# A change to a kernel

A Trainium2 kernel in raw Bass. Each change is traced through the code before it is run; then its result is given, and at the end why.

## The inputs

From the reference program:

~~~python
D_MODEL = 1024
BATCH = 1
SEQ = 256
DEPTH = 2
N_MIXERS = 2
N_A = (DEPTH + 1) // 2
N_B = DEPTH // 2
LRU_WIDTH = D_MODEL
N_LRU_BLOCKS = 4
LRU_BLOCK = LRU_WIDTH // N_LRU_BLOCKS
CONV_WIDTH = 4
LRU_C = 8.0
A_MIN = 0.9
A_MAX = 0.999
HEAD_DIM = 64
N_HEADS = D_MODEL // HEAD_DIM
Q_BLOCK = 128
D_FF = int(math.ceil(8 * D_MODEL / 3 / 256)) * 256
RMS_EPS = 1e-6
DEPTH_2 = 1
MOBA_HEADS = 8
MOBA_HEAD_DIM = 64
MOBA_BLOCK = 256
MOBA_TOPK = 3
MOBA_Q_CHUNK = 64
DIFF_HEADS = 4
DIFF_HEAD_DIM = 64
ATTN_Q_BLOCK = 128
ROPE_THETA = 10000.0
N_GROUPS = 4
EXPERTS_PER_GROUP = 8
N_EXPERTS = N_GROUPS * EXPERTS_PER_GROUP
EXPERT_TOPK = 2
D_EXPERT = 512
NORM_EPS = 1e-6
NEG_INF = -1e30
MOBA_WIDTH = MOBA_HEADS * MOBA_HEAD_DIM
DIFF_QK_WIDTH = DIFF_HEADS * 2 * DIFF_HEAD_DIM
DIFF_V_WIDTH = DIFF_HEADS * 2 * DIFF_HEAD_DIM
_SEGMENTS = (MOBA_WIDTH, MOBA_WIDTH, MOBA_WIDTH, DIFF_QK_WIDTH, DIFF_QK_WIDTH, DIFF_V_WIDTH, D_MODEL, D_MODEL)
IN_WIDTH = sum(_SEGMENTS)
def setup_inputs(seed=0):
    out = dict(first_inputs(seed))
    for name, value in second_inputs(seed + 1).items():
        if name != "x":
            out[name + "_2"] = value
    return out
def setup_inputs(seed=0):
    import zlib
    import numpy as np
    out = dict(_drawn_inputs(seed))
    spreads = {}
    factors = {'lru_gate_b': 8.0,
     'b_ada_2': 3.224,
     'norm1_g_2': 8.0,
     'lambda_q1_2': 8.0,
     'lambda_k1_2': 8.0,
     'lambda_k2_2': 8.0,
     'diff_subln_g_2': 8.0,
     'norm2_g_2': 5.242,
     'b_group_2': 7.684,
     'b_expert_2': 8.0,
     'final_g_2': 2.949}
    for name, (base, spread) in spreads.items():
        noise = np.random.default_rng([zlib.crc32(name.encode()), seed]).standard_normal(out[name].shape)
        drawn = base * np.exp(spread * noise) if base else spread * noise
        out[name] = jnp.asarray(drawn.astype(out[name].dtype))
    for name, factor in factors.items():
        out[name] = (out[name] * factor).astype(out[name].dtype)
    return out
~~~

## The kernel

This version passes the check below. Parts that the changes do not touch are left out, as marked.

~~~python
from contextlib import ExitStack
import numpy as np
import concourse.bass as bass
from concourse import mybir
F32 = mybir.dt.float32
F32R = mybir.dt.float32r
I32 = mybir.dt.int32
ALU = mybir.AluOpType
ACT = mybir.ActivationFunctionType
AX_X = mybir.AxisListType.X
P = 128
SEQ = 256
D = 1024
KC = D // P
TC = SEQ // P
D_FF = 2816
FFN_COLS = 256
FFN_STEPS = D_FF // FFN_COLS
HEADS = 16
HD = 64
N_EXP, N_GRP, GRP = 32, 4, 8
D_EXP = 512
EC = D_EXP // P
SLOTS = 2 * SEQ
SC = SLOTS // P
WIN = 64
SLOT_PAD = SLOTS + WIN
EPS = 1e-6
SCALE = HD ** -0.5
NEG = -1e30
LAM_INIT = 0.2
HALF = KC // 2
C_ID, C_AFTER, C_BEFORE, C_ONES, C_ROT, C_STICK, C_NEG = 0, 128, 256, 384, 512, 640, 1024
C_IOTA = 1408
N_CONST = C_IOTA + GRP
R_MIX, R_FFN, R_BIN, R_CW, R_CB, R_GB, R_LAM, R_BOUT, R_FIN1, N_ROWS_A = 0, 16, 32, 48, 80, 88, 104, 112, 120, 128
R_N1, R_N2, R_FIN, R_ADA, R_SUB, R_C, N_ROWS_B = 0, 8, 16, 24, 72, 73, 81
UNITS = ([f"rec{i}" for i in range(2)] + [f"gb{i}" for i in range(2)] + ["gates"] + [f"lo{i}" for i in range(2)]
# ... lines 39 to 42 left out
UNIT = 4096
FFN_UNIT = 6144
RING_A = 3 * UNIT
MATRIX = 4096
PART_PAIRS = ((0, 0), (1, 0), (0, 1))
UNIT_NO = {n: i for i, n in enumerate(UNITS)}
TILES = ([f"rec{i}" for i in range(4)] + [f"gb{i}" for i in range(4)] + [f"gate{n}_{g}" for n in range(4) for g in range(2)]
# ... lines 50 to 54 left out
TILE_NO = {n: i for i, n in enumerate(TILES)}
SUMMED = [n for n in UNITS if n[:2] in ("lo", "wo") or n[:3] in ("ffn", "out")]
LAST_TILE = {"rec0": "rec1", "rec1": "rec3", "gb0": "gb1", "gb1": "gb3", "gates": "gate3_1", "q0": "q1", "q1": "q3", "k0": "k1",
             "k1": "k3", "v0": "v1", "v1": "v3", "qm": "qm1", "km": "km1", "vm": "vm1", "qd": "qd1", "kd": "kd1", "vd": "vd1",
             "gm0": "gm1", "gm1": "gm3", "gd0": "gd1", "gd1": "gd3", "pm": "ym3", "pd": "yd3"}
def summed_by(name):
    return SUMMED.index(name) + 1
# ... lines 62 to 69 left out
    before = []
# ... lines 71 to 74 left out
def program(nc, a, out):
    places, unit_before = ring_places()
    with ExitStack() as ctx:
        def sb(name, shape, dt=F32):
            return ctx.enter_context(nc.sbuf_tensor(name, shape, dt))
        def sem(name):
            return ctx.enter_context(nc.semaphore(name))
# ... lines 82 to 85 left out
        with nc.sbuf_tensor("big_parts", [P, 2048 + 9728], F32R) as big_parts:
# ... lines 87 to 96 left out
        ps = ctx.enter_context(nc.psum_tensor("ps", [P, 8, 512], F32))
        ident = cst[:, C_ID:C_ID + P]
        after = cst[:, C_AFTER:C_AFTER + P]
        before = cst[:, C_BEFORE:C_BEFORE + P]
# ... lines 101 to 105 left out
        def flat(lo, n):
            return big[:, lo:lo + n]
        def fm(lo, k=KC):
            return flat(lo, k * SEQ).rearrange("p (k t) -> p k t", k=k)
        hT = fm(0)
        WORK = 2048
# ... lines 112 to 130 left out
        TMP = WORK + 8192
# ... lines 132 to 144 left out
        comb = flat(10752, 1024).rearrange("p (c s) -> p c s", c=TC)
        xw = ring_a[:, 2 * UNIT:2 * UNIT + KC * WIN].rearrange("p (k s) -> p k s", k=KC)
        hidE = ring_a[0:WIN, 2 * UNIT + 512:2 * UNIT + 1024]
        yE = [ring_a[0:WIN, 2 * UNIT + 1024 + 512 * h:2 * UNIT + 1536 + 512 * h] for h in range(2)]
        hidT = [big_parts[:, KC * SLOT_PAD + i * EC * WIN:KC * SLOT_PAD + (i + 1) * EC * WIN].rearrange("p (k s) -> p k s", k=EC) for i in range(2)]
        xp = [big_parts[:, 10752 + i * KC * WIN:10752 + (i + 1) * KC * WIN].rearrange("p (k s) -> p k s", k=KC) for i in range(2)]
        ystok = flat(5120, SC * D).rearrange("p (s f) -> p s f", s=SC)
        otok = flat(2048, 2048).rearrange("p (c f) -> p c f", c=TC)
        w_route = flat(WORK + 9728 - KC * 36, KC * 36).rearrange("p (k n) -> p k n", k=KC)
        def col(row, table=0):
            i = row + (N_ROWS_A if table else 0)
            return cols[:, i:i + 1]
# ... lines 157 to 186 left out
            sem(n) for n in ("osq_done", "osum_done", "oms_done", "oroot_done", "on_ready"))
        merged_ready = sem("merged_ready")
        logit_done, gexp_done, gmax_done, e2_done, m2_ready, mask_ready, pos_done = (
            sem(n) for n in ("logit_done", "gexp_done", "gmax_done", "e2_done", "m2_ready", "mask_ready", "pos_done"))
        htok_pe, htok_ev, pick_ready, comb_ready, gather_pe, gather_ev, combT_pe, combT_ev = (
            sem(n) for n in ("htok_pe", "htok_ev", "pick_ready", "comb_ready", "gather_pe", "gather_ev", "combT_pe", "combT_ev"))
        info_ready = sem("info_ready")
        g_loaded = [sem(f"g_loaded{i}") for i in range(2)]
        u_loaded, d_loaded = sem("u_loaded"), sem("d_loaded")
        g_used = sem("g_used")
        u_hi, u_lo, d_hi, d_lo = ([sem(f"{n}{h}") for h in range(2)] for n in ("u_hi", "u_lo", "d_hi", "d_lo"))
        xw_ready, xp_ready = sem("xw_ready"), sem("xp_ready")
        gu_done, silu_done, hid_done, hidT_pe, hidT_hi, hidT_lo, down_done, y_ev = (
            [sem(f"{n}{h}") for h in range(2)] for n in ("gu_done", "silu_done", "hid_done", "hidT_pe", "hidT_hi", "hidT_lo", "down_done", "y_ev"))
        ywin_pe, win_evac = sem("ywin_pe"), sem("win_evac")
        yt_pe, yt_act, yt_dve, y2_done, fin_pe, fin_ev, stored = (
            sem(n) for n in ("yt_pe", "yt_act", "yt_dve", "y2_done", "fin_pe", "fin_ev", "stored"))
        def unit_view(name):
            at, _ = places[UNIT_NO[name]]
            v = ring_a[:, at:at + UNIT]
            if name == "gates":
                return v.rearrange("p (g n c d) -> p g n c d", g=2, n=4, c=2)
            if name[:2] in ("lo", "wo", "pm", "pd") or name[:3] == "out":
                return v.rearrange("p (k f) -> p k f", k=4)
            return v.rearrange("p (k f) -> p k f", k=KC)
        def ffn_views(slot):
            v = ring_a[:, slot * FFN_UNIT:(slot + 1) * FFN_UNIT]
            return (v[:, 0:2048].rearrange("p (k f) -> p k f", k=KC), v[:, 2048:4096].rearrange("p (k f) -> p k f", k=KC),
                    v[:, 4096:6144].rearrange("p (k f) -> p k f", k=2))
        def unit_source(name):
            def columns(w, c):
                return w[:, c * 512:(c + 1) * 512].rearrange("(k p) n -> p k n", p=P)
            def krows(w, c):
                return w[c * 512:(c + 1) * 512, :].rearrange("(k p) n -> p k n", p=P)
# ... lines 221 to 243 left out
        def wait_unit(eng, name):
            s, n = load_count[name]
            eng.wait_ge(a_loaded[s], 16 * n)
        def wait_used(eng, name):
            if name in SUMMED:
                eng.wait_ge(unit_summed, summed_by(name))
            else:
                eng.wait_ge(tile_done, TILE_NO[LAST_TILE[name]] + 1)
        def wait_tile(eng, name):
            eng.wait_ge(tile_done, TILE_NO[name] + 1)
        def wait_evac(eng, name):
            t = TILE_NO[name]
            eng.wait_ge(evac[t % 4], t // 4 + 1)
        def bank(name):
            return ps[:, TILE_NO[name] % 4, :]
        def evac_sem(name):
            return evac[TILE_NO[name] % 4]
        def kf(v, k):
            return v.rearrange("p (k f) -> p k f", k=k)
        g_place = [kf(ring_b[:, i * MATRIX:(i + 1) * MATRIX], KC) for i in range(2)]
        u_place, d_place = kf(ring_a[:, 0:MATRIX], KC), kf(ring_a[:, MATRIX:2 * MATRIX], EC)
        u_part = [kf(parts[:, i * MATRIX:(i + 1) * MATRIX], KC) for i in range(2)]
        d_part = [kf(parts[:, (2 + i) * MATRIX:(3 + i) * MATRIX], EC) for i in range(2)]
        def window(buf, start, w):
            at = nc.s_assert_within(start + w * WIN, 0, SLOTS, skip_runtime_bounds_check_because="w * WIN is less than the expert's slots, which end by SLOTS, or w is 0")
            return buf[:, bass.ds(at, WIN)] if len(buf.shape) == 2 else buf[:, :, bass.ds(at, WIN)]
        def load_matrix(eng, dst, w, e, done):
            eng.dma_start(dst, a[w][0, bass.ds(e, 1)].rearrange("e (k p) f -> p (e k) f", p=P)).then_inc(done, 16)
# ... lines 272 to 288 left out
            def load_ffn(layer, i, slot, gu_free=None, dn_free=None):
                g, u, dn = ffn_views(slot)
                if gu_free is not None:
                    sp.wait_ge(ffn_gu, gu_free)
                w_in, w_out = a["ffn_w_in"][layer], a["ffn_w_out"][layer]
                sp.dma_start(g, w_in[:, bass.ds(i * FFN_COLS, FFN_COLS)].rearrange("(k p) n -> p k n", p=P)).then_inc(fi_loaded[slot], 16)
                sp.dma_start(u, w_in[:, bass.ds(i * FFN_COLS + D_FF, FFN_COLS)].rearrange("(k p) n -> p k n", p=P)).then_inc(fi_loaded[slot], 16)
                if dn_free is not None:
                    sp.wait_ge(unit_summed, dn_free)
                sp.dma_start(dn, w_out[bass.ds(i * FFN_COLS, FFN_COLS), :].rearrange("(k p) n -> p k n", p=P)).then_inc(fo_loaded[slot], 16)
            def load_ffn_layer(layer):
                base = summed_by(f"ffn{layer}_0")
                for i in range(2):
                    wait_used(sp, unit_before[UNIT_NO[f"ffn{layer}_{i}"]])
                    load_ffn(layer, i, i)
                gu = layer * FFN_STEPS + 1
                with sp.Fori(0, (FFN_STEPS - 3) // 2) as j:
                    for i in range(2):
                        load_ffn(layer, 2 * j + 2 + i, i, 2 * j + gu + i, 2 * j + base + i)
                load_ffn(layer, FFN_STEPS - 1, 0, gu + FFN_STEPS - 3, base + FFN_STEPS - 3)
# ... lines 309 to 323 left out
            def load_after(e, s):
                sp.wait_ge(u_lo[1], e + 1)
                load_matrix(sp, u_place, "w_up_2", e + 1, u_loaded)
                sp.wait_ge(d_lo[1], e + 1)
                load_matrix(sp, d_place, "w_down_2", e + 1, d_loaded)
                if s is not None:
                    sp.wait_ge(g_used, e + 1)
                    load_matrix(sp, g_place[s], "w_gate_2", e + 2, g_loaded[s])
# ... lines 332 to 339 left out
        def _(pool):
# ... lines 341 to 356 left out
            ]
            pool.dma_start(cst[:], a["constants"]).then_inc(const_in, 16)
            for dst, r, src in rows:
                pool.dma_start(dst[r:r + src.shape[0], :], src).then_inc(rows_in, 16)
            pool.dma_start(bias36[:, 0:N_GRP], a["b_group_2"].to_broadcast([P, N_GRP])).then_inc(lam_in, 16)
            pool.dma_start(bias36[:, N_GRP:], a["b_expert_2"].to_broadcast([P, N_EXP])).then_inc(lam_in, 16)
            for i, n in enumerate(("lambda_q1_2", "lambda_k1_2", "lambda_q2_2", "lambda_k2_2")):
                pool.dma_start(small[:, i * HD:(i + 1) * HD], a[n].to_broadcast([P, HD])).then_inc(lam_in, 16)
            for u in range(12):
                if u >= 2:
                    pool.wait_ge(ada_used, u - 1)
                dst = ring_b[:, (u % 2) * UNIT:(u % 2 + 1) * UNIT].rearrange("p (k f) -> p k f", k=KC)
                pool.dma_start(dst, a["w_ada_2"][0][:, u * 512:(u + 1) * 512].rearrange("(k p) n -> p k n", p=P)).then_inc(ada_loaded[u % 2], 16)
            for h in range(HEADS):
                pool.wait_ge(w_exp, h + 1)
                nc.gpsimd.tensor_tensor(sk_e[h % 2], sk_e[h % 2], stick, ALU.mult).then_inc(w_done, 1)
            pool.wait_ge(x_ready, 7)
            pool.dma_start(w_route[:, :, 0:N_GRP], a["w_group_2"][0].rearrange("(k p) n -> p k n", p=P)).then_inc(route_in, 16)
            pool.dma_start(w_route[:, :, N_GRP:], a["w_expert_2"][0].rearrange("(k p) n -> p k n", p=P)).then_inc(route_in, 16)
            pool.dma_start(slot_no, a["slot_numbers"]).then_inc(slotno_in, 16)
            pool.wait_ge(gather_ev, KC + 1)
            pool.wait_ge(combT_ev, 2)
            pool.wait_ge(info_ready, 1)
            with pool.Fori(0, N_EXP) as e:
                start = pool.value_load(info[0:1, bass.ds(e, 1)], min_val=0, max_val=SLOTS)
                n_win = pool.value_load(info[0:1, bass.ds(e + N_EXP, 1)], min_val=1, max_val=SEQ // WIN)
                first = pool.value_load(info[0:1, bass.ds(e + 2 * N_EXP, 1)], min_val=0, max_val=N_EXP + SLOTS // WIN)
                with pool.Fori(0, n_win) as w:
                    pool.wait_ge(gu_done[1], first + w + 1)
                    nc.gpsimd.tensor_copy(xw, window(xs, start, w)).then_inc(xw_ready, 1)
                    nc.gpsimd.tensor_copy(xp[0], window(xs, start, w))
                    pool.drain()
                    nc.gpsimd.tensor_tensor(xp[1], xw, xp[0].bitcast(F32), ALU.subtract).then_inc(xp_ready, 1)
        @block.scalar
        def _(act):
            n_chain = [0]
            def link(ins):
                n_chain[0] += 1
                ins.then_inc(act_ch, 1)
                act.wait_ge(act_ch, n_chain[0])
            def norm_square(n):
                act.wait_ge(x_ready, n + 1)
                nc.scalar.activation(hT, xT[:], ACT.Square).then_inc(sq_done, 1)
            def norm_root(n):
                act.wait_ge(ms_done, n + 1)
                nc.scalar.activation(rstd[:], rstd[:], ACT.Sqrt).then_inc(root_done, 1)
            def norm_shift(n, shift):
                for k in range(KC):
                    act.wait_ge(h_part, KC * (n - 5) + k + 1)
                    ins = nc.scalar.activation(hT[:, k], hT[:, k], ACT.Identity, bias=ada[:, shift + k:shift + k + 1])
                ins.then_inc(h_ready, 1)
            def copy_pair(name, dst, func=ACT.Copy):
                wait_tile(act, name)
                nc.scalar.activation(dst, bank(name), func).then_inc(evac_sem(name), 1)
            lam = cols[:, R_LAM:R_LAM + 8]
            act.wait_ge(setup_ev, 2)
            nc.scalar.activation(small[:, 256:264], cols[:, N_ROWS_A + R_C:N_ROWS_A + R_C + 8], ACT.Silu).then_inc(mod_ready, 1)
            link(nc.scalar.activation(small[:, 272:280], lam, ACT.Abs))
            link(nc.scalar.activation(small[:, 272:280], small[:, 272:280], ACT.Exp, scale=-1.0))
# ... lines 416 to 431 left out
            for n in range(4):
                for g in range(2):
                    name = f"gate{n}_{g}"
                    wait_tile(act, name)
                    for d in range(2):
# ... lines 437 to 448 left out
            for hf in range(2):
                act.wait_ge(ratio_done, hf + 1)
                half = tb[:, HALF * hf:HALF * hf + HALF]
                nc.scalar.activation(half, half, ACT.Sqrt, scale=2.0).then_inc(mult_done, 1)
            def ffn(layer):
                def silu(slot, step):
                    act.wait_ge(ffn_gu, step + 1)
                    nc.scalar.activation(hid[:, slot], ps[:, 2 * slot, :], ACT.Silu).then_inc(ffn_silu, 1)
                base = layer * FFN_STEPS
                silu(0, base)
                for s in range(1, 3):
                    silu(s % 2, base + s)
                with act.Fori(0, (FFN_STEPS - 3) // 2) as j:
                    silu(1, 2 * j + base + 3)
                    silu(0, 2 * j + base + 4)
# ... lines 464 to 473 left out
            def soft(h):
                b = h % 2
                act.wait_ge(z_done, h + 1)
                if h >= 2:
                    act.wait_ge(o_done, h - 1)
                link(nc.scalar.activation(sk_e[b], ps[:, b, 0:384], ACT.Abs, scale=SCALE))
                link(nc.scalar.activation(sk_e[b], sk_e[b], ACT.Exp, scale=-1.0))
                nc.scalar.activation(sk_e[b], sk_e[b], ACT.Ln, bias=1.0).then_inc(soft_done, 1)
            def weights(h):
                act.wait_ge(arg_done, h + 1)
                nc.scalar.activation(sk_e[h % 2], sk_t[h % 2], ACT.Exp).then_inc(w_exp, 1)
            def o_copy(c):
                act.wait_ge(o_done, 2 * c + 2)
                nc.scalar.activation(hT[:, c], ps[:, 4 + c % 2, 0:256], ACT.Copy).then_inc(o_evac, 1)
# ... lines 488 to 517 left out
            def expo(s):
                act.wait_ge(s_max, s + 1)
                p, m, t = pbuf[s % 2], 304 + 4 * (s % 2), 312 + 4 * (s % 2)
                nc.scalar.activation(p[:, 0:128], p[:, 0:128], ACT.Exp, bias=small[:, m:m + 1], accum_out=small[:, t:t + 1])
                nc.scalar.activation(p[:, 128:384], p[:, 128:384], ACT.Exp, bias=small[:, m + 1:m + 2],
                                     accum_out=small[:, t + 1:t + 2]).then_inc(p_exp, 1)
            def pt_copy(u):
                act.wait_ge(t_done, u + 1)
                if u >= 2:
                    act.wait_ge(av_done, u - 1)
                nc.scalar.activation(ptb[u % 2], ps[:, 6, 0:384], ACT.Copy).then_inc(pt_evac, 1)
            def av_copy(u):
                act.wait_ge(av_done, u + 1)
                dst = qm[:, u // 2] if u < 8 else qd[:, u - 8]
                nc.scalar.activation(dst, ps[:, 7, 0:256], ACT.Copy).then_inc(av_evac, 1)
            def gate(name, dst):
                wait_tile(act, name)
                nc.scalar.activation(dst, bank(name), ACT.Sigmoid).then_inc(evac_sem(name), 1)
            expo(0)
            for u in range(12):
# ... lines 538 to 543 left out
                if u < 8 and u % 2 == 1:
                    gate(f"gm{u // 2}", gm[:, u - 1:u + 1])
                if u >= 8:
                    gate(f"gd{u - 8}", gd[:, 2 * u - 16:2 * u - 14])
                if u >= 8 or u % 2 == 1:
                    av_copy(u)
# ... lines 550 to 572 left out
            act.wait_ge(info_ready, 1)
            def expert(e):
                n_win = act.value_load(info[0:1, bass.ds(e + N_EXP, 1)], min_val=1, max_val=SEQ // WIN)
                first = act.value_load(info[0:1, bass.ds(e + 2 * N_EXP, 1)], min_val=0, max_val=N_EXP + SLOTS // WIN)
                act.wait_ge(u_loaded, 16 * e + 16)
                for h in range(2):
                    cols_h = slice(h * 256, (h + 1) * 256)
                    nc.scalar.activation(u_part[0][:, :, cols_h], u_place[:, :, cols_h], ACT.Copy).then_inc(u_hi[h], 1)
                act.wait_ge(d_loaded, 16 * e + 16)
                for h in range(2):
                    nc.scalar.activation(d_part[0][:, 2 * h:2 * h + 2], d_place[:, 2 * h:2 * h + 2], ACT.Copy).then_inc(d_hi[h], 1)
                with act.Fori(0, n_win) as w:
                    for h in range(2):
                        act.wait_ge(gu_done[h], first + w + 1 + h)
                        nc.scalar.activation(hidE[:, h * 256:(h + 1) * 256], ps[0:WIN, h, 0:256], ACT.Silu).then_inc(silu_done[h], 1)
                    act.wait_ge(down_done[0], first + w + 1)
                    nc.scalar.activation(yE[0], ps[0:WIN, 4, :], ACT.Copy).then_inc(y_ev[0], 1)
                act.wait_ge(gu_done[1], first + n_win + 1)
                act.sem_inc(g_used, 1)
                act.wait_ge(down_done[1], first + n_win)
            with act.Fori(0, N_EXP) as e:
                expert(e)
            for q in range(0, 8, 2):
                act.wait_ge(yt_pe, q + 1)
                nc.scalar.activation(ystok[:, q // 2, 0:512], ps[:, q, :], ACT.Copy).then_inc(yt_act, 1)
            norm_square(7)
            norm_root(7)
            for q in range(4):
                act.wait_ge(fin_pe, q + 1)
                nc.scalar.activation(otok[:, q // 2, (q % 2) * 512:(q % 2 + 1) * 512], ps[:, q, :], ACT.Copy).then_inc(fin_ev, 1)
        @block.vector
        def _(dve):
            n_chain = [0]
            def link(ins):
                n_chain[0] += 1
                ins.then_inc(dve_ch, 1)
                dve.wait_ge(dve_ch, n_chain[0])
            def norm_scale(n, gains, last=None, dst=hT):
                dve.wait_ge(sum_done, n + 1)
                nc.vector.tensor_scalar(rstd[:], ps[:, 7, 0:SEQ], 1.0 / D, EPS, ALU.mult, ALU.add).then_inc(ms_done, 1)
                dve.wait_ge(root_done, n + 1)
                link(nc.vector.reciprocal(rstd[:], rstd[:]))
                for k in range(KC):
                    ins = nc.vector.scalar_tensor_tensor(out=dst[:, k], in0=xT[:, k], scalar=gains(k), in1=rstd[:], op0=ALU.mult, op1=ALU.mult)
                    if last is None:
                        ins.then_inc(h_part, 1)
                if last is not None:
                    ins.then_inc(last, 1)
# ... lines 621 to 650 left out
            for hf in range(2):
                hs = slice(HALF * hf, HALF * hf + HALF)
                wait_evac(dve, f"gate{2 * hf}_1")
                wait_evac(dve, f"gate{2 * hf + 1}_1")
                dve.wait_ge(conv_done, 2)
                link(nc.vector.tensor_tensor(ib[:, hs], ib[:, hs], cv[:, hs], ALU.mult))
# ... lines 657 to 676 left out
            def add_residual(last):
                wait_used(dve, last)
                for b in range(4):
                    ins = nc.vector.tensor_tensor(xT[:, 2 * b:2 * b + 2], ps[:, 4 + b, :].rearrange("p (k t) -> p k t", k=2), xT[:, 2 * b:2 * b + 2], ALU.add)
                ins.then_inc(x_ready, 1)
            def ffn(layer):
                def gate_up(slot, step):
                    dve.wait_ge(ffn_silu, step + 1)
                    nc.vector.tensor_tensor(hid[:, slot], hid[:, slot], ps[:, 2 * slot + 1, :], ALU.mult).then_inc(ffn_hid, 1)
                base = layer * FFN_STEPS
                for s in range(3):
                    gate_up(s % 2, base + s)
                with dve.Fori(0, (FFN_STEPS - 3) // 2) as j:
                    gate_up(1, 2 * j + base + 3)
                    gate_up(0, 2 * j + base + 4)
# ... lines 692 to 714 left out
            def soft_mask(h):
                b = h % 2
                dve.wait_ge(soft_done, h + 1)
                if h >= 2:
                    dve.wait_ge(suf_done, h - 1)
                    dve.wait_ge(w_exp, h - 1)
                link(nc.vector.tensor_scalar(sk_p[b], ps[:, b, 0:384], SCALE, 0.0, ALU.mult, ALU.max))
                link(nc.vector.tensor_tensor(sk_p[b], sk_p[b], sk_e[b], ALU.add))
                link(nc.vector.scalar_tensor_tensor(out=sk_t[b], in0=ps[:, b, 0:384], scalar=SCALE, in1=sk_p[b], op0=ALU.mult, op1=ALU.subtract))
                nc.vector.tensor_tensor(sk_p[b], sk_p[b], stick, ALU.mult).then_inc(spm_done, 1)
            def argument(h):
                b = h % 2
                dve.wait_ge(suf_done, h + 1)
                nc.vector.tensor_tensor(sk_t[b], sk_t[b], ps[:, 2 + b, 0:384], ALU.subtract).then_inc(arg_done, 1)
# ... lines 729 to 765 left out
            def masked_max(s):
                b = s % 2
                p, m = pbuf[b], 304 + 4 * b
                dve.wait_ge(s_done, s + 1)
                if 2 <= s < 10:
                    dve.wait_ge(t_done, s - 1)
                elif s >= 10:
                    dve.wait_ge(t_done, (s - 8) // 2 + 8)
                link(nc.vector.scalar_tensor_tensor(out=p, in0=ps[:, 4 + b, 0:384], scalar=SCALE, in1=negm, op0=ALU.mult, op1=ALU.add))
                nc.vector.reduce_max(small[:, m:m + 1], p[:, 0:128], AX_X)
                link(nc.vector.reduce_max(small[:, m + 1:m + 2], p[:, 128:384], AX_X))
                nc.vector.tensor_scalar(small[:, m:m + 2], small[:, m:m + 2], -1.0, None, ALU.mult).then_inc(s_max, 1)
            def norm_head(u):
                b = u % 2
                dve.wait_ge(p_exp, u + 1)
                r = 312 + 4 * b
                link(nc.vector.reciprocal(small[:, r + 2:r + 4], small[:, r:r + 2]))
                p = pbuf[b]
                nc.vector.tensor_scalar(p[:, 0:128], p[:, 0:128], small[:, r + 2:r + 3], None, ALU.mult)
                nc.vector.tensor_scalar(p[:, 128:384], p[:, 128:384], small[:, r + 3:r + 4], None, ALU.mult).then_inc(p_norm, 1)
            def norm_diff(u):
                dve.wait_ge(p_exp, 8 + 2 * (u - 8) + 2)
                nc.vector.reciprocal(small[:, 314:316], small[:, 312:314])
                link(nc.vector.reciprocal(small[:, 318:320], small[:, 316:318]))
                link(nc.vector.tensor_scalar(small[:, 318:320], small[:, 318:320], small[:, 302:303], None, ALU.mult))
                nc.vector.tensor_scalar(pbuf[1][:, 0:128], pbuf[1][:, 0:128], small[:, 318:319], None, ALU.mult)
                link(nc.vector.tensor_scalar(pbuf[1][:, 128:384], pbuf[1][:, 128:384], small[:, 319:320], None, ALU.mult))
                for q, (lo, hi) in enumerate(((0, 128), (128, 384))):
                    ins = nc.vector.scalar_tensor_tensor(out=pbuf[0][:, lo:hi], in0=pbuf[0][:, lo:hi], scalar=small[:, 314 + q:315 + q],
                                                         in1=pbuf[1][:, lo:hi], op0=ALU.mult, op1=ALU.subtract)
                ins.then_inc(p_norm, 1)
# ... lines 797 to 807 left out
            link(nc.vector.tensor_scalar(flat(0, 1024), ps[:, 4:6, :].rearrange("p b n -> p (b n)"), 1.0 / P, EPS, ALU.mult, ALU.add))
            nc.vector.nop().then_inc(oms_done, 1)
            dve.wait_ge(oroot_done, 1)
            link(nc.vector.reciprocal(flat(0, 1024), flat(0, 1024)))
# ... lines 812 to 827 left out
            def gated_residual(at, bank0):
                for k in range(KC):
                    ins = nc.vector.scalar_tensor_tensor(out=xT[:, k], in0=ps[:, bank0 + k // 2, (k % 2) * 256:(k % 2 + 1) * 256],
                                                         scalar=ada[:, at + k:at + k + 1], in1=xT[:, k], op0=ALU.mult, op1=ALU.add)
                ins.then_inc(x_ready, 1)
# ... lines 833 to 836 left out
            def sm(lo, n=1):
                return small[:, lo:lo + n]
            def both(f):
                for c in range(TC):
                    ins = f(c)
                link(ins)
            V = nc.vector
# ... lines 844 to 849 left out
            def first_max(src, n, top, dst, tmp):
                both(lambda c: V.tensor_scalar(sm(dst(c), n), sm(src(c), n), sm(top(c)), -64.0, ALU.is_equal, ALU.mult))
                both(lambda c: V.tensor_tensor(sm(dst(c), n), sm(dst(c), n), iota8[:, 0:n], ALU.add))
                both(lambda c: V.tensor_reduce(sm(tmp + c), sm(dst(c), n), AX_X, ALU.min))
                both(lambda c: V.tensor_scalar(sm(dst(c), n), sm(dst(c), n), sm(tmp + c), None, ALU.is_equal))
# ... lines 855 to 881 left out
            START = 0
# ... lines 883 to 891 left out
            for c in range(TC):
                link(V.tensor_scalar(pick_t, slot_no, sm(384 + c), None, ALU.is_equal))
                link(V.scalar_tensor_tensor(out=pick[:, c], in0=slot_no, scalar=sm(386 + c), in1=pick_t, op0=ALU.is_equal, op1=ALU.add))
            V.nop().then_inc(pick_ready, 1)
            for c in range(TC):
                link(V.tensor_scalar(pick_t, slot_no, sm(384 + c), sm(154 + c), ALU.is_equal, ALU.mult))
                link(V.tensor_scalar(comb[:, c], slot_no, sm(386 + c), sm(156 + c), ALU.is_equal, ALU.mult))
                link(V.tensor_tensor(comb[:, c], comb[:, c], pick_t, ALU.add))
            V.nop().then_inc(comb_ready, 1)
            link(V.tensor_scalar(sm(96, 32), sm(32, 32), float(WIN), 1.0, ALU.is_gt, ALU.add))
            for w in range(2, SEQ // WIN):
# ... lines 903 to 909 left out
            link(V.memset(xs[:, :, SLOTS:], 0.0))
            V.nop().then_inc(gather_ev, 1)
            dve.wait_ge(info_ready, 1)
            dve.wait_ge(combT_ev, 2)
            V.nop().then_inc(win_evac, 1)
            def expert(e):
                start = dve.value_load(info[0:1, bass.ds(e, 1)], min_val=0, max_val=SLOTS)
                n_win = dve.value_load(info[0:1, bass.ds(e + N_EXP, 1)], min_val=1, max_val=SEQ // WIN)
                first = dve.value_load(info[0:1, bass.ds(e + 2 * N_EXP, 1)], min_val=0, max_val=N_EXP + SLOTS // WIN)
                for h in range(2):
                    cols_h = slice(h * 256, (h + 1) * 256)
                    dve.wait_ge(u_hi[h], e + 1)
                    V.tensor_tensor(u_part[1][:, :, cols_h], u_place[:, :, cols_h], u_part[0][:, :, cols_h].bitcast(F32), ALU.subtract).then_inc(u_lo[h], 1)
                for h in range(2):
                    k2 = slice(2 * h, 2 * h + 2)
                    dve.wait_ge(d_hi[h], e + 1)
                    V.tensor_tensor(d_part[1][:, k2], d_place[:, k2], d_part[0][:, k2].bitcast(F32), ALU.subtract).then_inc(d_lo[h], 1)
                with dve.Fori(0, n_win) as w:
                    for h in range(2):
                        dve.wait_ge(silu_done[h], first + w + 1)
                        half = hidE[:, h * 256:(h + 1) * 256]
                        V.tensor_tensor(half, half, ps[0:WIN, h, 256:512], ALU.mult).then_inc(hid_done[h], 1)
                        dve.wait_ge(hidT_pe[h], first + w + 1)
                        turned = ps[:, 2 + h, 0:2 * WIN].rearrange("p (k s) -> p k s", k=2)
                        V.tensor_copy(hidT[0][:, 2 * h:2 * h + 2], turned).then_inc(hidT_hi[h], 1)
                        dve.wait_ge(hidT_hi[h], first + w + 1)
                        V.tensor_tensor(hidT[1][:, 2 * h:2 * h + 2], turned, hidT[0][:, 2 * h:2 * h + 2].bitcast(F32), ALU.subtract).then_inc(hidT_lo[h], 1)
                    dve.wait_ge(down_done[1], first + w + 1)
                    V.tensor_copy(yE[1], ps[0:WIN, 5, :]).then_inc(y_ev[1], 1)
                    dve.wait_ge(ywin_pe, first + w + 1)
                    V.tensor_copy(window(ys, start, w).rearrange("p (b k) s -> p b k s", b=2),
                                  ps[:, 6:8, 0:HALF * WIN].rearrange("p b (k s) -> p b k s", k=HALF)).then_inc(win_evac, 1)
            with dve.Fori(0, N_EXP) as e:
                expert(e)
            for q in range(1, 8, 2):
                dve.wait_ge(yt_pe, q + 1)
# ... lines 946 to 948 left out
            norm_scale(7, lambda k: col(R_FIN + k, 1), h_ready)
        @block.tensor
        def _(pe):
            mm = nc.tensor.matmul
            def norm_sums(n):
                pe.wait_ge(sq_done, n + 1)
                for k in range(KC):
                    ins = mm(ps[:, 7, 0:SEQ], ones, hT[:, k], start=(k == 0), stop=(k == KC - 1))
                ins.then_inc(sum_done, 1)
            def start_tile(name):
                t = TILE_NO[name]
                if t >= 4:
                    pe.wait_ge(evac[t % 4], t // 4)
                return bank(name)
            def product_pair(name, w, m, kn, rhs):
                b = start_tile(name)
                for d in range(2):
                    for k in range(kn):
                        ins = mm(b[:, d * 256:(d + 1) * 256], w[:, k, (m + d) * P:(m + d + 1) * P], rhs[:, k], start=(k == 0), stop=(k == kn - 1))
                ins.then_inc(tile_done, 1)
            def token_major(name, w, x, c):
                b = start_tile(name)
                for k in range(KC):
                    ins = mm(b, x[:, k, c * P:(c + 1) * P], w[:, k], start=(k == 0), stop=(k == KC - 1))
                ins.then_inc(tile_done, 1)
            def accumulate(w, kn, k_first, rhs, first, last):
                for k in range(kn):
                    r = rhs(k_first + k)
                    for f in range(KC):
                        ins = mm(ps[:, 4 + f // 2, (f % 2) * 256:(f % 2 + 1) * 256], w[:, k, f * P:(f + 1) * P], r,
                                 start=(first and k == 0 and f % 2 == 0), stop=(last and k == kn - 1), skip_group_check=True)
                return ins
            pe.wait_ge(const_in, 16)
            pe.wait_ge(xtok_in, 16)
            for q in range(4):
                for d in range(2):
                    for c in range(TC):
                        ins = nc.tensor.transpose(ps[:, q, d * 256 + c * P:d * 256 + (c + 1) * P], xtok[:, c, (2 * q + d) * P:(2 * q + d + 1) * P], ident)
                ins.then_inc(setup_pe, 1)
            pe.wait_ge(rows_in, 16 * 15)
            nc.tensor.transpose(ps[:, 4, 0:N_ROWS_A], rows_a[0:N_ROWS_A, :], ident[0:N_ROWS_A, 0:N_ROWS_A]).then_inc(setup_pe, 1)
            nc.tensor.transpose(ps[:, 5, 0:N_ROWS_B], rows_b[0:N_ROWS_B, :], ident[0:N_ROWS_B, 0:N_ROWS_B]).then_inc(setup_pe, 1)
            norm_sums(0)
            pe.wait_ge(h_ready, 1)
# ... lines 993 to 1000 left out
            for n in range(4):
                if n % 2 == 0:
                    pe.wait_ge(conv_done, n // 2 + 1)
                for g in range(2):
                    b = start_tile(f"gate{n}_{g}")
                    for d in range(2):
                        for c in range(2):
# ... lines 1008 to 1015 left out
            def ffn(layer):
                base = layer * FFN_STEPS
                def gate_up(slot, step, loads):
                    wg, wu, _ = ffn_views(slot)
                    pe.wait_ge(fi_loaded[slot], 32 * loads)
                    for j, w in enumerate((wg, wu)):
                        for d in range(2):
                            for k in range(KC):
                                ins = mm(ps[:, 2 * slot + j, d * 256:(d + 1) * 256], w[:, k, d * P:(d + 1) * P], hT[:, k], start=(k == 0), stop=(k == KC - 1))
                    ins.then_inc(ffn_gu, 1)
                def down(slot, step, loads, first=False, last=False):
                    pe.wait_ge(fo_loaded[slot], 16 * loads)
                    pe.wait_ge(ffn_hid, step + 1)
                    ins = accumulate(ffn_views(slot)[2], 2, 0, lambda k: hid[:, slot, k * 256:(k + 1) * 256], first, last)
                    ins.then_inc(unit_summed, 1)
                l0 = 6 * layer
# ... lines 1032 to 1048 left out
            def ada_sum(u):
                pe.wait_ge(ada_used, u + 1)
                for j in range(4):
                    ins = mm(ps[:, 6, 4 * u + j:4 * u + j + 1], ada_acc[:, u % 2, j * P:(j + 1) * P], ones[:, 0:1], start=True, stop=True)
                ins.then_inc(ada_psum, 1)
# ... lines 1054 to 1069 left out
            def scores(h):
                lo = (h % 2) * HD
                if h >= 2:
                    pe.wait_ge(spm_done, h - 1)
                q, k, b = qT[lo:lo + HD, h // 2], kT[lo:lo + HD, h // 2], ps[:, h % 2]
                mm(b[:, 0:256], k[:, 0:P], q, start=True, stop=True)
                mm(b[:, 256:384], k[:, P:], q[:, P:], start=True, stop=True).then_inc(z_done, 1)
            def suffix(h):
                b = ps[:, 2 + h % 2]
                pe.wait_ge(spm_done, h + 1)
                if h >= 2:
                    pe.wait_ge(arg_done, h - 1)
                mm(b[:, 0:384], after, sk_p[h % 2], start=True, stop=False, skip_group_check=True)
                mm(b[:, 128:256], ones, sk_p[h % 2][:, 256:384], start=False, stop=True, skip_group_check=True).then_inc(suf_done, 1)
            def values(h):
                lo, c = (h % 2) * HD, h // 2
                b = ps[lo:lo + HD, 4 + c % 2]
                pe.wait_ge(w_done, h + 1)
                if h >= 4 and h % 2 == 0:
                    pe.wait_ge(o_evac, c - 1)
                mm(b[:, 0:256], vtok[:, 0, h * HD:(h + 1) * HD], sk_e[h % 2][:, 0:256], start=True, stop=False, skip_group_check=True)
                mm(b[:, 128:256], vtok[:, 1, h * HD:(h + 1) * HD], sk_e[h % 2][:, 256:384], start=False, stop=True, skip_group_check=True).then_inc(o_done, 1)
# ... lines 1092 to 1125 left out
            def softmax_scores(s):
                q, k = (qm, km) if s < 8 else (qd, kd)
                c, lo = (s % 8) // 2, (s % 2) * HD
                b = ps[:, 4 + s % 2]
                if s >= 2:
                    pe.wait_ge(s_max, s - 1)
                mm(b[:, 0:128], q[lo:lo + HD, c, 0:P], k[lo:lo + HD, c, 0:P], start=True, stop=True)
                mm(b[:, 128:384], q[lo:lo + HD, c, P:], k[lo:lo + HD, c, :], start=True, stop=True).then_inc(s_done, 1)
            def next_scores(u):
                if u < 8:
                    softmax_scores(u)
                elif u < 12:
                    softmax_scores(2 * u - 8)
                    softmax_scores(2 * u - 7)
            def gate_tile(nm, i):
                if i % 2 == 0:
                    wait_unit(pe, f"{nm}{i // 2}")
                product_pair(f"{nm}{i}", unit_view(f"{nm}{i // 2}"), 2 * (i % 2), KC, hT)
# ... lines 1144 to 1146 left out
            for u in range(12):
# ... lines 1148 to 1152 left out
                for i in range(3):
                    ins = nc.tensor.transpose(ps[:, 6, i * P:(i + 1) * P], p[:, i * P:(i + 1) * P], ident)
                ins.then_inc(t_done, 1)
                if u < 8 and u % 2 == 1:
# ... lines 1157 to 1195 left out
            for q in range(4):
                for j in range(4):
                    ins = nc.tensor.transpose(ps[:, q, j * P:(j + 1) * P], hT[:, 4 * (q % 2) + j, (q // 2) * P:(q // 2 + 1) * P], ident)
                ins.then_inc(htok_pe, 1)
            pe.wait_ge(mask_ready, 1)
# ... lines 1201 to 1215 left out
            for q in range(2):
                for s in range(2):
                    for c in range(TC):
                        ins = nc.tensor.transpose(ps[:, 4 + q, s * 256 + c * P:s * 256 + (c + 1) * P],
                                                  comb[:, c, (2 * q + s) * P:(2 * q + s + 1) * P], ident)
                ins.then_inc(combT_pe, 1)
            pe.wait_ge(gather_ev, KC + 1)
            pe.wait_ge(combT_ev, 2)
            pe.wait_ge(info_ready, 1)
            def expert(e, s, loads):
                wg = g_place[s]
                n_win = pe.value_load(info[0:1, bass.ds(e + N_EXP, 1)], min_val=1, max_val=SEQ // WIN)
                first = pe.value_load(info[0:1, bass.ds(e + 2 * N_EXP, 1)], min_val=0, max_val=N_EXP + SLOTS // WIN)
                with pe.Fori(0, n_win) as w:
                    pe.wait_ge(xw_ready, first + w + 1)
                    pe.wait_ge(g_loaded[s], loads)
                    def gate(h):
                        for k in range(KC):
                            mm(ps[0:WIN, h, 0:256], xw[:, k], wg[:, k, h * 256:(h + 1) * 256], start=(k == 0), stop=(k == KC - 1))
                    def up(h):
                        pe.wait_ge(u_lo[h], e + 1)
                        for k in range(KC):
                            for i, (px, pw) in enumerate(PART_PAIRS):
                                ins = mm(ps[0:WIN, h, 256:512], xp[px][:, k], u_part[pw][:, k, h * 256:(h + 1) * 256],
                                         start=(k == 0 and i == 0), stop=(k == KC - 1 and i == 2))
                        ins.then_inc(gu_done[h], 1)
                    def turn(dst, rows, waits):
                        if waits:
                            return mm(dst, rows, ident[0:WIN, 0:WIN], start=True, stop=True)
                        return nc.tensor.transpose(dst, rows, ident[0:WIN, 0:WIN])
                    def hidden_transposes(h):
                        pe.wait_ge(hid_done[h], first + w + 1)
                        for k in range(2):
                            ins = turn(ps[:, 2 + h, k * WIN:(k + 1) * WIN], hidE[:, (2 * h + k) * P:(2 * h + k + 1) * P], k == 0)
                        ins.then_inc(hidT_pe[h], 1)
                    def down(k, h):
                        for i, (px, pw) in enumerate(PART_PAIRS):
                            ins = mm(ps[0:WIN, 4 + h, :], hidT[px][:, k], d_part[pw][:, k, h * 512:(h + 1) * 512],
                                     start=(k == 0 and i == 0), stop=(k == EC - 1 and i == 2), skip_group_check=True)
                        return ins
                    gate(0)
                    pe.wait_ge(xp_ready, first + w + 1)
                    up(0)
                    gate(1)
                    hidden_transposes(0)
                    up(1)
                    pe.wait_ge(d_lo[0], e + 1)
                    pe.wait_ge(hidT_lo[0], first + w + 1)
                    down(0, 0)
                    down(0, 1)
                    hidden_transposes(1)
                    down(1, 0)
                    down(1, 1)
                    pe.wait_ge(d_lo[1], e + 1)
                    pe.wait_ge(hidT_lo[1], first + w + 1)
                    for h in range(2):
                        down(2, h)
                        down(3, h).then_inc(down_done[h], 1)
                    pe.wait_ge(win_evac, first + w + 1)
                    for h in range(2):
                        pe.wait_ge(y_ev[h], first + w + 1)
                        for j in range(HALF):
                            ins = turn(ps[:, 6 + h, j * WIN:(j + 1) * WIN], yE[h][:, j * P:(j + 1) * P], j == 0)
                    ins.then_inc(ywin_pe, 1)
            nc.tensor.nop().then_inc(gu_done[1], 1)
            with pe.Fori(0, N_EXP // 2) as j:
                for s in range(2):
                    expert(2 * j + s, s, 16 * j + 16)
            first = pe.value_load(info[0:1, 3 * N_EXP - 1:3 * N_EXP], min_val=N_EXP - 1, max_val=N_EXP + SLOTS // WIN)
            n_win = pe.value_load(info[0:1, 2 * N_EXP - 1:2 * N_EXP], min_val=1, max_val=SEQ // WIN)
            pe.wait_ge(win_evac, first + n_win + 1)
            for q in range(8):
                for j in range(4):
                    ins = nc.tensor.transpose(ps[:, q, j * P:(j + 1) * P], ys[:, 4 * (q % 2) + j, (q // 2) * P:(q // 2 + 1) * P], ident)
                ins.then_inc(yt_pe, 1)
            pe.wait_ge(yt_act, 4)
            pe.wait_ge(yt_dve, 4)
# ... lines 1293 to 1298 left out
            for q in range(4):
                for j in range(4):
                    ins = nc.tensor.transpose(ps[:, q, j * P:(j + 1) * P], hT[:, 4 * (q % 2) + j, (q // 2) * P:(q // 2 + 1) * P], ident)
                ins.then_inc(fin_pe, 1)
def constant_arrays():
# ... lines 1304 to 1308 left out
    table[:, C_ONES:C_ONES + P] = 1.0
    half = HD // 2
    for o in range(P):
        if o % HD < half:
            table[o + half, C_ROT + o] = -1.0
        else:
            table[o - half, C_ROT + o] = 1.0
    strict = (i[:, None] < i[None, :]).astype(np.float32)
    table[:, C_STICK:C_STICK + 384] = np.concatenate([strict, np.ones((P, P)), strict], axis=1)
# ... lines 1318 to 1321 left out
    ang = (inv[:, None] * np.arange(SEQ, dtype=np.float32)[None, :]).astype(np.float32)
    ang = ang[i % half]
    rope = np.concatenate([np.cos(ang), np.sin(ang)], axis=1).astype(np.float32)
    slots = np.broadcast_to(np.arange(SLOTS, dtype=np.float32), (P, SLOTS)).copy()
    return {"constants": table, "rope": rope, "slot_numbers": slots}
_INS = ["x", "mix_norm", "ffn_norm", "final_norm", "lru_w_in", "lru_b_in", "lru_conv_w", "lru_conv_b", "lru_gate_w", "lru_gate_b",
# ... lines 1328 to 1331 left out
def kernel(**inputs):
# ... lines 1333 to 1337 left out
    for name, array in {**given, **constant_arrays()}.items():
        arrays[f"in_{name}"] = array
        aps[name] = nc.dram_tensor(f"in_{name}", array.shape, mybir.dt.from_np(array.dtype), kind="ExternalInput").ap()
    out = nc.dram_tensor("out", (1, SEQ, D), F32, kind="ExternalOutput").ap()
# ... lines 1342 to 1345 left out
~~~

## The check

Each version is built for the chip and then run in the instruction-level simulator with its race detector on. The run must end, and the outputs must be finite and agree with the reference within bounds. A version can fail by a data race, a semaphore race, a deadlock, NaN or inf, wrong values, a read of memory that it has not written, or a refusal by the build. The simulator fills memory that was never written with NaN and refuses most reads of bytes that still belong to an earlier tile.

## Change 1, to the kernel above

~~~diff
--- before.py
+++ after.py
@@ -196,8 +196,9 @@
         g_used = sem("g_used")
         u_hi, u_lo, d_hi, d_lo = ([sem(f"{n}{h}") for h in range(2)] for n in ("u_hi", "u_lo", "d_hi", "d_lo"))
         xw_ready, xp_ready = sem("xw_ready"), sem("xp_ready")
-        gu_done, silu_done, hid_done, hidT_pe, hidT_hi, hidT_lo, down_done, y_ev = (
-            [sem(f"{n}{h}") for h in range(2)] for n in ("gu_done", "silu_done", "hid_done", "hidT_pe", "hidT_hi", "hidT_lo", "down_done", "y_ev"))
+        gate_done, silu_done = sem("gate_done"), sem("silu_done")
+        up_done, hid_done, hidT_pe, hidT_hi, hidT_lo, down_done, y_ev = (
+            [sem(f"{n}{h}") for h in range(2)] for n in ("up_done", "hid_done", "hidT_pe", "hidT_hi", "hidT_lo", "down_done", "y_ev"))
         ywin_pe, win_evac = sem("ywin_pe"), sem("win_evac")
         yt_pe, yt_act, yt_dve, y2_done, fin_pe, fin_ev, stored = (
             sem(n) for n in ("yt_pe", "yt_act", "yt_dve", "y2_done", "fin_pe", "fin_ev", "stored"))
@@ -382,7 +383,7 @@
                 n_win = pool.value_load(info[0:1, bass.ds(e + N_EXP, 1)], min_val=1, max_val=SEQ // WIN)
                 first = pool.value_load(info[0:1, bass.ds(e + 2 * N_EXP, 1)], min_val=0, max_val=N_EXP + SLOTS // WIN)
                 with pool.Fori(0, n_win) as w:
-                    pool.wait_ge(gu_done[1], first + w + 1)
+                    pool.wait_ge(up_done[1], first + w + 1)
                     nc.gpsimd.tensor_copy(xw, window(xs, start, w)).then_inc(xw_ready, 1)
                     nc.gpsimd.tensor_copy(xp[0], window(xs, start, w))
                     pool.drain()
@@ -582,12 +583,11 @@
                 for h in range(2):
                     nc.scalar.activation(d_part[0][:, 2 * h:2 * h + 2], d_place[:, 2 * h:2 * h + 2], ACT.Copy).then_inc(d_hi[h], 1)
                 with act.Fori(0, n_win) as w:
-                    for h in range(2):
-                        act.wait_ge(gu_done[h], first + w + 1 + h)
-                        nc.scalar.activation(hidE[:, h * 256:(h + 1) * 256], ps[0:WIN, h, 0:256], ACT.Silu).then_inc(silu_done[h], 1)
+                    act.wait_ge(gate_done, first + w + 1)
+                    nc.scalar.activation(hidE, ps[0:WIN, 0, :], ACT.Silu).then_inc(silu_done, 1)
                     act.wait_ge(down_done[0], first + w + 1)
                     nc.scalar.activation(yE[0], ps[0:WIN, 4, :], ACT.Copy).then_inc(y_ev[0], 1)
-                act.wait_ge(gu_done[1], first + n_win + 1)
+                act.wait_ge(up_done[1], first + n_win + 1)
                 act.sem_inc(g_used, 1)
                 act.wait_ge(down_done[1], first + n_win)
             with act.Fori(0, N_EXP) as e:
@@ -926,11 +926,12 @@
                     V.tensor_tensor(d_part[1][:, k2], d_place[:, k2], d_part[0][:, k2].bitcast(F32), ALU.subtract).then_inc(d_lo[h], 1)
                 with dve.Fori(0, n_win) as w:
                     for h in range(2):
-                        dve.wait_ge(silu_done[h], first + w + 1)
+                        dve.wait_ge(silu_done, first + w + 1)
+                        dve.wait_ge(up_done[h], first + w + 1 + h)
                         half = hidE[:, h * 256:(h + 1) * 256]
-                        V.tensor_tensor(half, half, ps[0:WIN, h, 256:512], ALU.mult).then_inc(hid_done[h], 1)
+                        V.tensor_tensor(half, half, ps[0:WIN, 1 + h, 0:256], ALU.mult).then_inc(hid_done[h], 1)
                         dve.wait_ge(hidT_pe[h], first + w + 1)
-                        turned = ps[:, 2 + h, 0:2 * WIN].rearrange("p (k s) -> p k s", k=2)
+                        turned = ps[:, 3 * (1 - h), 0:2 * WIN].rearrange("p (k s) -> p k s", k=2)
                         V.tensor_copy(hidT[0][:, 2 * h:2 * h + 2], turned).then_inc(hidT_hi[h], 1)
                         dve.wait_ge(hidT_hi[h], first + w + 1)
                         V.tensor_tensor(hidT[1][:, 2 * h:2 * h + 2], turned, hidT[0][:, 2 * h:2 * h + 2].bitcast(F32), ALU.subtract).then_inc(hidT_lo[h], 1)
@@ -1229,16 +1230,17 @@
                 with pe.Fori(0, n_win) as w:
                     pe.wait_ge(xw_ready, first + w + 1)
                     pe.wait_ge(g_loaded[s], loads)
-                    def gate(h):
+                    def gate():
                         for k in range(KC):
-                            mm(ps[0:WIN, h, 0:256], xw[:, k], wg[:, k, h * 256:(h + 1) * 256], start=(k == 0), stop=(k == KC - 1))
+                            ins = mm(ps[0:WIN, 0, :], xw[:, k], wg[:, k], start=(k == 0), stop=(k == KC - 1))
+                        ins.then_inc(gate_done, 1)
                     def up(h):
                         pe.wait_ge(u_lo[h], e + 1)
                         for k in range(KC):
                             for i, (px, pw) in enumerate(PART_PAIRS):
-                                ins = mm(ps[0:WIN, h, 256:512], xp[px][:, k], u_part[pw][:, k, h * 256:(h + 1) * 256],
+                                ins = mm(ps[0:WIN, 1 + h, 0:256], xp[px][:, k], u_part[pw][:, k, h * 256:(h + 1) * 256],
                                          start=(k == 0 and i == 0), stop=(k == KC - 1 and i == 2))
-                        ins.then_inc(gu_done[h], 1)
+                        ins.then_inc(up_done[h], 1)
                     def turn(dst, rows, waits):
                         if waits:
                             return mm(dst, rows, ident[0:WIN, 0:WIN], start=True, stop=True)
@@ -1246,24 +1248,23 @@
                     def hidden_transposes(h):
                         pe.wait_ge(hid_done[h], first + w + 1)
                         for k in range(2):
-                            ins = turn(ps[:, 2 + h, k * WIN:(k + 1) * WIN], hidE[:, (2 * h + k) * P:(2 * h + k + 1) * P], k == 0)
+                            ins = turn(ps[:, 3 * (1 - h), k * WIN:(k + 1) * WIN], hidE[:, (2 * h + k) * P:(2 * h + k + 1) * P], k == 0)
                         ins.then_inc(hidT_pe[h], 1)
                     def down(k, h):
                         for i, (px, pw) in enumerate(PART_PAIRS):
                             ins = mm(ps[0:WIN, 4 + h, :], hidT[px][:, k], d_part[pw][:, k, h * 512:(h + 1) * 512],
                                      start=(k == 0 and i == 0), stop=(k == EC - 1 and i == 2), skip_group_check=True)
                         return ins
-                    gate(0)
+                    gate()
                     pe.wait_ge(xp_ready, first + w + 1)
                     up(0)
-                    gate(1)
+                    up(1)
                     hidden_transposes(0)
-                    up(1)
                     pe.wait_ge(d_lo[0], e + 1)
                     pe.wait_ge(hidT_lo[0], first + w + 1)
                     down(0, 0)
+                    hidden_transposes(1)
                     down(0, 1)
-                    hidden_transposes(1)
                     down(1, 0)
                     down(1, 1)
                     pe.wait_ge(d_lo[1], e + 1)
@@ -1277,7 +1278,7 @@
                         for j in range(HALF):
                             ins = turn(ps[:, 6 + h, j * WIN:(j + 1) * WIN], yE[h][:, j * P:(j + 1) * P], j == 0)
                     ins.then_inc(ywin_pe, 1)
-            nc.tensor.nop().then_inc(gu_done[1], 1)
+            nc.tensor.nop().then_inc(up_done[1], 1)
             with pe.Fori(0, N_EXP // 2) as j:
                 for s in range(2):
                     expert(2 * j + s, s, 16 * j + 16)
~~~

### Trace

1. Hunks in order.
 - Semaphores: `gu_done[2]` and `silu_done[2]` become `gate_done`, a single `silu_done` and `up_done[2]`; sixteen names before, 2 + 14 = 16 after.
 - Pool: waits on `up_done[1]` before writing `xw` and `xp`.
 - Scalar: one Silu over `ps[0:WIN, 0, :]` into all of `hidE`; the wait ahead of `g_used` becomes `up_done[1]`.
 - Vector: waits on `silu_done` and `up_done[h]`, reads the up product from bank 1+h, and reads `turned` from bank 3*(1-h), i.e. bank 3 for h=0 and bank 0 for h=1.
 - Tensor: `gate()` writes 512 columns of bank 0, `up(h)` writes bank 1+h, and transposes write bank 3 or 0. The order is gate, up 0, up 1, turn 0, down(0,0), turn 1, down(0,1), and so on.
 - The starting nop increments `up_done[1]`.

2. Shapes. `wg = g_place[s]` is `kf(ring_b[... MATRIX], KC)`, hence [128, 8, 512], and `wg[:, k]` is [128, 512]. `xw[:, k]` is [128, 64], so the output is [64, 512] fp32, 2048 bytes. The Trainium skill's PSUM page allows one matmul at most one 2 KiB bank, and 512 columns fill it exactly. `hidE` is `ring_a[0:WIN, 2*UNIT+512 : 2*UNIT+1024]`, [64, 512], matching the Silu input. Each half used by `V.tensor_tensor` is [64, 256], matching `ps[0:WIN, 1+h, 0:256]`. That instruction has only one PSUM input. `turned` remains [128, 2, 64], matching two key blocks of `hidT`. Legal.

3. Counts, with g = first + w. Before the loops `up_done[1]` is 1, and `up_done[0]`, `gate_done` and `silu_done` are 0.
 - g=0: Pool waits `up_done[1] >= 1`, met by the nop. PE finishes gate, so `gate_done` is 1; Scalar waits for 1. `up_done[0]` becomes 1 and `up_done[1]` becomes 2. Vector waits `first + w + 1 + h`: 1 for h=0, 2 for h=1. Both demand this window's product.
 - g=1: Pool waits for 2, i.e. window 0's `up(1)`. Vector waits for 2 and 3.
 - g=20: Vector needs 21 and 22; after twenty earlier windows the counts are 20 and 21, so the old values cannot pass.
 - Last window of an expert, g = first+n_win-1: `up_done[1]` becomes first+n_win+1, exactly the wait before `act.sem_inc(g_used, 1)`. The gate reads of `wg` come before `up(1)` on PE, and the skill states that matmuls complete in program order. The gate buffer is free then.
 Only PE increments `gate_done` and `up_done`; only Scalar increments `silu_done`. No second source meets a wait.

4. Can Pool overwrite `xw` early? On PE, window g's `xw` is read only in `gate()`, and `xp` in `up(0)` and `up(1)`. All come before the `up(1)` increment, for which Pool waits before window g+1. Closed by `pool.wait_ge(up_done[1], first + w + 1)`.

5. Bank 0 has two uses: gate product and turn of half 1. Does turn 1 overwrite gate values before Silu reads them? PE waits `hid_done[1] >= g+1`; Vector raised it after `dve.wait_ge(silu_done, first + w + 1)`, and Silu covers the whole bank. So Scalar's read has ended. Does the next `gate()` overwrite `turned`? PE passed `pe.wait_ge(hidT_lo[1], first + w + 1)` before `down(2, 0)`, and `hidT_lo[1]` is raised by the second and last Vector reader of `turned`. Closed, including across experts, because the PE sequence continues in order.

6. Banks 1, 2 and 3. Vector reads bank 1 while PE may write bank 2: different banks. Next window's `up(0)` overwrites bank 1 after PE has met `hid_done[0]`, raised by its reader; bank 2 likewise through `hid_done[1]`. Bank 3 is rewritten at the next turn 0, after `hidT_lo[0]` was met. While Scalar reads bank 0 for Silu, PE writes 1, 2 or 3. While Vector reads bank 3, PE is held at `hidT_lo[0]`. While Vector reads bank 0, PE writes 4 and 5. No two engines share a bank at once.

7. `hidE`: Silu now writes the second half at once, earlier than before. Its previous readers are PE's turns 0 and 1 of window g-1. They precede gate g on PE and complete first, so `gate_done >= g+1` covers them. Vector's in-place products are covered by `hid_done` to PE to `gate_done`. Within the window, Vector touches either half only after `silu_done`. Closed.

8. Does the new order deadlock? PE needs Pool's copies, then `u_lo`, for the ups. Neither awaits this window's turns. Turn 0 needs `hid_done[0]`: Silu requires gate only, Vector requires `up_done[0]`. Then `hidT_lo[0]` follows turn 0. Vector moves to h=1, with `up_done[1]` already issued before turn 0, so `hid_done[1]` arrives; turn 1 follows and Vector finishes h=1. `down_done[0]` and `[1]` release Scalar and Vector copies, and `ywin_pe` the last evacuation. Every awaited item precedes its waiter in the printed queues. `d_lo` is produced before Vector's window loop.

9. Accumulation. Gate starts at k=0 and stops at k=7 alone in bank 0. Each up group is 24 matmuls alone in its bank. Turn 1 may clear bits in bank 0, but gate has finished and the next gate begins with `start`. Between `down(0, 0)` and `down(0, 1)`, turn 1 affects bank 0 only; banks 4 and 5 each get their own first start. `down(1, 0)` still continues bank 4, and `hidT_lo[0]` covers both key blocks 0 and 1. The sums contain the same terms.

10. First and last use. Ahead of the expert loops PE waits `gather_ev`, `combT_ev` and `info_ready`; the gather's bank lines are left out, though banks 0 to 3 were already used in this phase. `up(1)` in bank 2 additionally waits `u_lo[1] >= 1`, after Vector's earlier queue. At the end, `win_evac` of the last window follows `ywin_pe`, which follows all reads of banks 0 to 3, so the `ys` transposes may reuse them. Whether an omitted line also holds the name `gate_done` cannot be seen; no printed line does.

11. Weighing: no fault is met on any traced schedule. The riskiest new access is turn 1 writing bank 0 over gate values, and next window's gate over `turned`. These close with `dve.wait_ge(silu_done, first + w + 1)` ahead of `hid_done[1]`, and `pe.wait_ge(hidT_lo[1], first + w + 1)`. The forecast is that the version passes.

Verdict before the run: it passes the check (chance of passing: 91 in 100).

### Result

The version passed the check.

## Why change 1 passed

A near version failed with a data race:

~~~text
PsumBankConflict: PSUM bank conflict (core 0): DVE READ(ps) and the earlier PE WRITE(ps) both use PSUM bank 1, partitions 0-31, and nothing orders them: the earlier instruction is PE instruction #2363 and engine DVE is only synchronized with PE instructions through #2343.
Prior Instruction I-4621 :  PE Matmult out=[dt.float32@ps_set+768:[[4096, 64], [1, 256]]] in=[dt.float32r@parts_set+3328:[[16384, 128], [1, 256]], dt.float32r@big_parts_set+11648:[[11776, 128], [1, 64]]] start_tensor_calc=False stop_tensor_calc=False tile_size=(128, 64) tile_position=(0, 0) 
[cut]
~~~

From that version to this one:

~~~diff
--- before.py
+++ after.py
@@ -930,7 +930,7 @@
                         dve.wait_ge(up_done[h], first + w + 1 + h)
                         half = hidE[:, h * 256:(h + 1) * 256]
-                        V.tensor_tensor(half, half, ps[0:WIN, 1, h * 256:(h + 1) * 256], ALU.mult).then_inc(hid_done[h], 1)
+                        V.tensor_tensor(half, half, ps[0:WIN, 1 + h, 0:256], ALU.mult).then_inc(hid_done[h], 1)
                         dve.wait_ge(hidT_pe[h], first + w + 1)
-                        turned = ps[:, 2 + h, 0:2 * WIN].rearrange("p (k s) -> p k s", k=2)
+                        turned = ps[:, 3 * (1 - h), 0:2 * WIN].rearrange("p (k s) -> p k s", k=2)
                         V.tensor_copy(hidT[0][:, 2 * h:2 * h + 2], turned).then_inc(hidT_hi[h], 1)
                         dve.wait_ge(hidT_hi[h], first + w + 1)
@@ -1239,5 +1239,5 @@
                         for k in range(KC):
                             for i, (px, pw) in enumerate(PART_PAIRS):
-                                ins = mm(ps[0:WIN, 1, h * 256:(h + 1) * 256], xp[px][:, k], u_part[pw][:, k, h * 256:(h + 1) * 256],
+                                ins = mm(ps[0:WIN, 1 + h, 0:256], xp[px][:, k], u_part[pw][:, k, h * 256:(h + 1) * 256],
                                          start=(k == 0 and i == 0), stop=(k == KC - 1 and i == 2))
                         ins.then_inc(up_done[h], 1)
@@ -1249,5 +1249,5 @@
                         pe.wait_ge(hid_done[h], first + w + 1)
                         for k in range(2):
-                            ins = turn(ps[:, 2 + h, k * WIN:(k + 1) * WIN], hidE[:, (2 * h + k) * P:(2 * h + k + 1) * P], k == 0)
+                            ins = turn(ps[:, 3 * (1 - h), k * WIN:(k + 1) * WIN], hidE[:, (2 * h + k) * P:(2 * h + k + 1) * P], k == 0)
                         ins.then_inc(hidT_pe[h], 1)
                     def down(k, h):
@@ -1261,8 +1261,8 @@
                     up(1)
                     hidden_transposes(0)
-                    hidden_transposes(1)
                     pe.wait_ge(d_lo[0], e + 1)
                     pe.wait_ge(hidT_lo[0], first + w + 1)
                     down(0, 0)
+                    hidden_transposes(1)
                     down(0, 1)
                     down(1, 0)
~~~

It could most easily have broken where Vector reads the first up half while PE runs `up(1)`. PE now issues `up(0)` and `up(1)` back to back, and Vector's h=0 multiply waits only for `silu_done` and `up_done[0]`. The line that keeps this right is `mm(ps[0:WIN, 1 + h, 0:256], ...)` with its matching Vector read: half 0 is in bank 1 and half 1 in bank 2.

The near version kept both halves in bank 1 at `h * 256`. Its message names PE writing `ps_set+768`, which is 512 + 256, so bank 1 from column 256. The operands `parts_set+3328` (6*512 + 256) and `big_parts_set+11648` (10752 + 512 + 6*64) are k=6, h=1, pair (1, 0): the 20th matmul of `up(1)`. Since 2343 + 20 = 2363, Vector was synchronized just through the end of `up(0)`. The read is likely the h=0 multiply.

The deciding rule, from the Trainium skill's PSUM page and the message, is that two engines must be ordered per bank and quadrant, even at disjoint columns. Bank 2 being taken, `turned` moved to bank 3 and bank 0. Bank 0 is free by then, because `hid_done[1]` follows `silu_done`, and `hidT_lo[1]` holds PE back before the next gate.

The trace in hindsight. The forecast was right. Step 6 decided it, with "Vector reads bank 1 while PE may write bank 2: different banks"; step 5 closed the reuse of bank 0. One clause of step 6 is false: "While Scalar reads bank 0 for Silu, PE writes 1, 2 or 3". Bank 3 is excluded, because turn 0 waits for `hid_done[0]`, which Vector raises only after `silu_done`; PE can write banks 1 and 2 only. The counts in step 3 and the 24 matmuls in step 9 recount correctly. Step 10 left open the gather's bank use and a possible second `gate_done` in left-out lines; the pass settles both for the simulator. Behaviour on a chip is not run.

To carry over. When a change lets PE start a second product while another engine reads the first, check that the two lie in different PSUM banks, not merely in different columns. Then check that each tenant displaced from the newly used bank has its last reader ordered before the new writer.
